# A change to a kernel

A Trainium2 kernel in raw Bass for eight cores. Each change is traced through the code before it is run; then its result is given, and at the end why.

## The inputs

From the reference program:

~~~python
D_MODEL = 1024
BATCH = 1
SEQ = 512
DEPTH = 1
CTX_LEN = 256
GRID_W = 64
A_HEADS = 8
A_DH = 64
A_DV = 2 * A_DH
A_WIDTH = A_HEADS * A_DV
H_HEADS = 8
H_DK = 128
H_DV = 128
H_WIDTH = H_HEADS * H_DV
CHUNK = 64
Q_BLOCK = 128
ROPE_BASE = 10000.0
EPS = 1e-6
IN_COLS = (
    ("attn_k", A_HEADS * 2 * A_DH),
    ("attn_v", A_WIDTH),
    ("hgrn_i", H_WIDTH),
    ("hgrn_f_fwd", H_HEADS * H_DK),
    ("hgrn_f_bwd", H_HEADS * H_DK),
    ("attn_q", A_HEADS * 2 * A_DH),
    ("hgrn_q", H_HEADS * H_DK),
    ("attn_z", A_WIDTH),
    ("hgrn_z", H_WIDTH),
    ("merge_gate", 2 * D_MODEL),
)
IN_WIDTH = (4 * A_HEADS * A_DH + A_WIDTH + H_WIDTH + 3 * H_HEADS * H_DK
            + A_WIDTH + H_WIDTH + 2 * D_MODEL)
kernel_name = "hybrid_diffattn_hgrn2_dit_layer"
_drawn_inputs = setup_inputs
def setup_inputs(seed: int = 0) -> dict:
    key = jax.random.key(seed)
    ks = jax.random.split(key, 24)
    D = D_MODEL
    def nrm(k, shape, s):
        return jax.random.normal(k, shape, jnp.float32) * s
    return {
        "x": nrm(ks[0], (BATCH, SEQ, D), 1.0),
        "c": nrm(ks[1], (BATCH, D), 1.0),
        "ctx": nrm(ks[2], (BATCH, CTX_LEN, D), 1.0),
        "c_ctx": nrm(ks[3], (D,), 1.0),
        "w_mod": nrm(ks[4], (DEPTH, D, 3 * D), D ** -0.5),
        "b_mod": nrm(ks[5], (DEPTH, 3 * D), 0.02),
        "norm_gain": 1.0 + nrm(ks[6], (DEPTH, D), 0.02),
        "w_in": nrm(ks[7], (DEPTH, D, IN_WIDTH), D ** -0.5),
        "q_norm_gain": 1.0 + nrm(ks[8], (DEPTH, A_DH), 0.02),
        "k_norm_gain": 1.0 + nrm(ks[9], (DEPTH, A_DH), 0.02),
        "lambda_q1": nrm(ks[10], (DEPTH, A_DH), 0.1),
        "lambda_k1": nrm(ks[11], (DEPTH, A_DH), 0.1),
        "lambda_q2": nrm(ks[12], (DEPTH, A_DH), 0.1),
        "lambda_k2": nrm(ks[13], (DEPTH, A_DH), 0.1),
        "subln_gain": 1.0 + nrm(ks[14], (DEPTH, A_DV), 0.02),
        "hgrn_lb_fwd": nrm(ks[15], (DEPTH + 1, H_HEADS * H_DK), 0.5),
        "hgrn_lb_bwd": nrm(ks[16], (DEPTH + 1, H_HEADS * H_DK), 0.5),
        "hgrn_norm_gain": 1.0 + nrm(ks[17], (DEPTH, H_DV), 0.02),
        "w_br_attn": nrm(ks[18], (DEPTH, A_WIDTH, D), A_WIDTH ** -0.5),
        "w_br_hgrn": nrm(ks[19], (DEPTH, H_WIDTH, D), H_WIDTH ** -0.5),
        "w_out": nrm(ks[20], (DEPTH, D, D), D ** -0.5),
    }
def setup_inputs(seed=0):
    import zlib
    import numpy as np
    out = dict(_drawn_inputs(seed))
    spreads = {}
    factors = {'b_mod': 3.099,
     'norm_gain': 7.153,
     'q_norm_gain': 8.0,
     'k_norm_gain': 8.0,
     'lambda_q1': 8.0,
     'lambda_q2': 4.428,
     'subln_gain': 8.0,
     'hgrn_lb_fwd': 8.0,
     'hgrn_lb_bwd': 8.0,
     'hgrn_norm_gain': 8.0}
    for name, (base, spread) in spreads.items():
        noise = np.random.default_rng([zlib.crc32(name.encode()), seed]).standard_normal(out[name].shape)
        drawn = base * np.exp(spread * noise) if base else spread * noise
        out[name] = jnp.asarray(drawn.astype(out[name].dtype))
    for name, factor in factors.items():
        out[name] = (out[name] * factor).astype(out[name].dtype)
    return out
~~~

## The kernel

This version passes the check below. Parts that the changes do not touch are left out, as marked.

~~~python
from contextlib import ExitStack
import concourse.bass as bass
from concourse import mybir
F32 = mybir.dt.float32
F32R = mybir.dt.float32r
I32 = mybir.dt.int32
ALU = mybir.AluOpType
ACT = mybir.ActivationFunctionType
AX = mybir.AxisListType
CORES = 8
P = 128
D = 1024
KB = D // P
# ... lines 14 to 16 left out
TOK = TL // CORES
# ... lines 18 to 20 left out
HEADS = 8
DH = 64
HO = HEADS * TOK
LEVELS = 6
UC = 256
RING = 3
SLOTS = 3
# ... lines 28 to 35 left out
for _n, _w in (("cc", 2 * KB), ("bm", 3 * KB), ("ng", KB), ("lb", 4 * HEADS), ("parts", 2), ("ident", P),
               ("gH", 1), ("gA", 1), ("gq", 1), ("gk", DH), ("sel", TOK), ("cosl", 4 * DH), ("sinl", 4 * DH),
               ("coso", TOK), ("sino", TOK), ("pairs", P), ("rot", P), ("mf", NEAR), ("mb", NEAR)):
    SMALL[_n] = slice(_at, _at + _w)
    _at += _w
SMALL_COLS = _at
SMALL_FIRST = SMALL["gH"].start
# ... lines 43 to 51 stand in the diff
        steps.append(what)
        while waiting:
            steps.append(("join",) + waiting.pop())
    def product():
        what = next(own)
        step("own", *what)
        waiting.append(what)
# ... lines 59 to 84 left out
    steps.append(("join",) + waiting.pop())
    return steps
STEPS = first_steps()
UNITS = list(MOD)
for _s in STEPS:
    if _s[0] in ("f", "b"):
        UNITS.append(_s)
    elif _s[0] == "own":
        UNITS.append(_s[1:])
# ... lines 94 to 122 stand in the diff
    def __call__(self, ins):
        self.n += 1
        ins.then_inc(self.sem, 1)
        self.eng.wait_ge(self.sem, self.n)
def hybrid_layer(nc, a, out):
    with ExitStack() as ctx:
        def sem(name):
            return ctx.enter_context(nc.semaphore(name))
        top = [(nc.sbuf_base + 63) // 64 * 64]
        def place(name, shape, dt=F32, offset=None):
            size = 4
            for d in shape[1:]:
                size *= d
            if offset is None:
                offset = top[0]
                top[0] += (size + 31) // 32 * 32
            return nc.alloc_sbuf_tensor_at(name, shape, dt, offset=offset)
        small = place("small", [P, SMALL_COLS])
        masks = place("masks", [TOK, LEVELS + 1, TOK], I32)
        wraw = [place(f"wraw{i}", [P, KB, UC]) for i in range(RING)]
# ... lines 143 to 151 stand in the diff
        modT = place("modT", [P, 2 * KB, 2])
        gatev = place("gatev", [P, KB])
        lbd = place("lbd", [P, 2, HEADS])
# ... lines 155 to 157 left out
        epsv, lamv, gqs, gAs, lame = (vecs[:, 0:1], vecs[:, 1:2], vecs[:, 2:3], vecs[:, 3:4], vecs[:, 4:6])
# ... lines 159 to 168 left out
        HT = top[0]
# ... lines 170 to 177 left out
        wraw_tail = place("wraw_tail", [P, KB, UC], offset=HT + 16384)
# ... lines 179 to 184 left out
        scans = top[0]
        KF_N, KB_N = NEAR + TC, NEAR + FAR + TC
        kf = place("kf", [P, 2, KF_N])
# ... lines 188 to 193 stand in the diff
        rotp = place("rotp", [P, 2 * UC], offset=scans + 12288)
        assert scans + 14336 <= top[0]
        ATh = place("ATh", [P, TILES, HO], F32R, offset=scans)
# ... lines 197 to 199 left out
        yHL = place("yHL", [P, KB, 2, TOK], F32R, offset=top[0] - 4096)
        A0 = top[0]
        AT = place("AT", [P, TILES, HO])
# ... lines 203 to 209 stand in the diff
        mH = place("mH", [P, HO], offset=A0 + 6144)
        yAL = place("yAL", [P, KB, 2, TOK], F32R, offset=A0 + 8192)
        mixQ = place("mixQ", [P, HO])
# ... lines 213 to 217 left out
        mHL = place("mHL", [P, KB, 2, TOK], F32R, offset=top[0] - 6144)
        KT = top[0]
        xt = place("xt", [P, TILES, D])
        qsq, qroot, qu, qcos, qsin, qr = (place(n, [P, HO], offset=KT + 2048 * i) for i, n in enumerate(
            ("qsq", "qroot", "qu", "qcos", "qsin", "qr")))
        gate_f = place("gate_f", [P, 2, HO], offset=KT + 12288)
# ... lines 224 to 234 stand in the diff
        cc = c["cc"].rearrange("p (k c) -> p k c", c=2)
        PS = ctx.enter_context(nc.psum_tensor("PS", [P, 8, 512], F32))
        ps = [PS[:, i, :] for i in range(8)]
        def two(i):
            return PS[:, i:i + 2, :].rearrange("p a b -> p (a b)")
# ... lines 240 to 247 stand in the diff
        dve_chain, act_chain, pool_chain = sem("dve_chain"), sem("act_chain"), sem("pool_chain")
# ... lines 249 to 263 left out
        u_ready, kn_ready = sem("u_ready"), sem("kn_ready")
# ... lines 265 to 271 stand in the diff
        gv_ready, o_copied = sem("gv_ready"), sem("o_copied")
        oss_ready, oroot_ready = sem("oss_ready"), sem("oroot_ready")
        y_ready, yh_ready, yl_ready = sem("y_ready"), sem("yh_ready"), sem("yl_ready")
# ... lines 275 to 283 left out
        def h_wait(eng, k):
            eng.wait_ge(h_lo, k + 1)
        def raw_wait(eng, n):
            eng.wait_ge(raw_in[RAW[n]], 16 * RAW[:n + 1].count(RAW[n]))
        def index(*unit):
            return UNITS.index(unit)
        def split_index(*unit):
            return SPLIT.index(index(*unit))
# ... lines 292 to 299 stand in the diff
                eng.wait_ge(kblk_ready, 3 * u + 3)
            elif what in ("f", "b"):
                eng.wait_ge(f_ready if what == "f" else b_ready, u + 1)
            else:
# ... lines 304 to 309 stand in the diff
            sp.dma_start(small[:, 0:SMALL_FIRST], a["small"][:, 0:SMALL_FIRST]).then_inc(small_in, 16)
            def tokens_load(i):
                sp.dma_start(xt[:, 2 * i:2 * i + 2, :],
                             a["tokens"][2 * i * P:(2 * i + 2) * P, :].rearrange("(t p) d -> p t d", p=P)
                             ).then_inc(x_in[i], 16)
            for n in range(len(UNITS)):
# ... lines 316 to 318 left out
                if before is not None:
                    if before in SPLIT:
                        lo_wait(sp, SPLIT.index(before))
                    elif before in PLAIN:
                        sp.wait_ge(plain_used, PLAIN.index(before) + 1)
# ... lines 324 to 330 stand in the diff
                    sp.dma_start(masks[:], a["masks"]).then_inc(masks_in, 16)
                    sp.dma_start(lamq[:], a["lam"].rearrange("p (i d) -> p i d", d=DH)).then_inc(lam_in, 16)
                if UNITS[n] == ("v", 0):
                    sp.wait_ge(hk_ready, 2 * TILES)
                    sp.dma_start(xo[:], a["x_own"]).then_inc(xo_in, 16)
            for i, ks in enumerate((slice(0, 6), slice(6, KB))):
                sp.wait_ge(out_ready, i + 1)
                sp.dma_start(out[:, ks, :],
                             mT[:].rearrange("p (k t) -> p k t", k=KB)[:, ks, :]).then_inc(out_done[i], 16)
            for i in range(2):
                sp.wait_ge(out_done[i], 16)
        @block.tensor
        def _(pe):
            mm = nc.tensor.matmul
# ... lines 345 to 348 left out
            def product(what, u, both):
                o = OWN.index((what, u))
                m = split_index(what, u)
                if (what, u) == ("hq", 0):
                    pe.wait_ge(own_ready, 1)
                lo_wait(pe, m)
                if o >= 2:
                    pe.wait_ge(prod_copied, o - 1)
                dst = ps[3 + o % 2][:, 0:UC]
                for k in range(KB):
                    mm(dst, both(k), split_buffer(m)[:, 0, k, :], start=(k == 0), stop=False)
                    last = mm(dst, both(k), split_buffer(m)[:, 1, k, :], start=False, stop=(k == KB - 1))
                last.then_inc(prod_ready, 1)
            def mod_product(u):
# ... lines 363 to 367 left out
                dst = ps[3 + o % 2][0:4, 0:UC]
# ... lines 369 to 373 left out
            def mod_join(u):
                o = OWN.index(("mod", u))
                pair = o // 2
                pe.wait_ge(prod_copied, o + 1)
                if pair >= 2:
                    pe.wait_ge(mod_final, pair - 1)
                rows = slice(0, 4)
                for cb in range(2):
                    j = 2 * (2 * (o % 2) + cb)
                    last = mm(ps[2 if pair % 2 else 7][:, j:j + 2], prod[rows, o % 2, cb * P:(cb + 1) * P],
                              c["parts"][rows, :], start=True, stop=True)
                last.then_inc(joined, 1)
# ... lines 386 to 406 stand in the diff
                              start=True, stop=True)
                last.then_inc(joined, 1)
            def own_h(k):
                return hown[:, k, :, :].rearrange("p a t -> p (a t)")
            def scan_values(u):
                n = index("i", u)
                raw_wait(pe, n)
                if u == 0:
                    pe.wait_ge(own_free, FINISHED.index("i"))
                for cb in range(2):
                    o = slice((2 * u + cb) * TOK, (2 * u + cb + 1) * TOK)
                    for k in range(KB):
                        last = mm(ps[7][:, o], wraw[RAW[n]][:, k, cb * P:(cb + 1) * P], sumH[:, k, o],
# ... lines 420 to 437 stand in the diff
                w = split_buffer(split_index("f", h))
# ... lines 439 to 442 left out
            def first_gate(k):
                if k == 0:
                    lo_wait(pe, split_index("f", 0))
                h_wait(pe, k)
                gate_f_block(0, k)
            def gate_f_logits(h):
                lo_wait(pe, split_index("f", h))
# ... lines 450 to 463 left out
            def scan_scores(h):
# ... lines 465 to 471 left out
                for t in range(TILES):
                    rows = slice(TOK, P) if t == 0 else slice(0, P)
                    dst = ps[6][rows, t * TOK:(t + 1) * TOK]
# ... lines 475 to 578 left out
            for i in range(2 * TILES):
                t, part = divmod(i, 2)
# ... lines 581 to 583 left out
                for k in range(KB):
                    src = hT[:, k, part, t * P:(t + 1) * P].bitcast(F32)
# ... lines 586 to 588 left out
                    key_transposes(10 + (i == 9))
# ... lines 590 to 597 stand in the diff
                last.then_inc(sum_ready, 1)
            def scores(h):
# ... lines 600 to 603 left out
                mm(ps[b + 1][:, 0:T - 512], qbd[:, h, :], kT[:, h, 512:T], start=True, stop=True).then_inc(s_ready, 1)
# ... lines 605 to 617 left out
            for d in range(KB):
                if d > 0:
                    scores(d)
                if d == 6:
                    pe.wait_ge(own_free, FINISHED.index("gv"))
                    pe.wait_ge(gacc_ready, 4)
                    for u in range(4):
                        for cb in range(2):
                            last = mm(ps[7][:, 2 * u + cb:2 * u + cb + 1], gacc[:, u, cb * P:(cb + 1) * P],
                                      ones[:, 0:1], start=True, stop=True)
                    last.then_inc(gv_ready, 1)
# ... lines 629 to 641 stand in the diff
            scan_values(1)
            pe.wait_ge(wTh_ready, HEADS)
            pe.wait_ge(wTl_ready, HEADS)
            for d in range(KB):
                token_sums(d, KB + d, wTh, wTl)
# ... lines 647 to 675 stand in the diff
            f = nc.scalar.activation
            def split_hi(m):
                n = SPLIT[m]
                w = P if UNITS[n][0] in ("f", "b") else UC
# ... lines 680 to 686 stand in the diff
                    split_wait(act, m - (SLOTS if m < FIRST_TAIL else len(wtail)))
                f(split_buffer(m)[:, 0, :, 0:w], raw_unit(n), ACT.Copy).then_inc(hi_ready, 1)
# ... lines 689 to 692 left out
            def prod_copy(what, u):
                o = OWN.index((what, u))
                rows = slice(0, 4 if what == "mod" else P)
# ... lines 696 to 706 stand in the diff
                act.wait_ge(x_in[i], 16)
                for t in (2 * i, 2 * i + 1):
                    link(f(sqx[:], xt[:, t, :], ACT.Square, accum_out=ssx[:, t:t + 1]))
                act.sem_inc(ssx_ready, 1)
            def xT_copy(t):
                act.wait_ge(xT_ready, t + 1)
                f(xnT[:, :, 0, t * P:(t + 1) * P], two(5 * (t % 2)).rearrange("p (k t) -> p k t", k=KB),
                  ACT.Copy).then_inc(xT_last, 1)
            def modulate(k):
# ... lines 716 to 720 left out
                src = xnT[:, k, 0, :]
                f(htmp[:, k % 4, 0:TL], src[:, 0:TL], ACT.Identity, scale=modT[:, KB + k, 0:1], bias=modT[:, k, 0:1])
                f(htmp[:, k % 4, TL:T], src[:, TL:T], ACT.Identity, scale=modT[:, KB + k, 1:2],
                  bias=modT[:, k, 1:2]).then_inc(h_ready, 1)
# ... lines 725 to 855 left out
            for t in range(TILES):
# ... lines 857 to 862 left out
                if t >= 2 and t < 5:
                    at = slice(2 * t - 4, 2 * t - 2)
                    f(ATh[:, at, :], AT[:, at, :], ACT.Copy).then_inc(ATh_ready, 1)
            def softmax_exp(h):
# ... lines 867 to 871 left out
                act.sem_inc(exp_ready, 1)
            def sum_copy(n):
                act.wait_ge(sum_ready, n + 1)
                if n == KB:
                    act.wait_ge(s_ready, HEADS)
# ... lines 877 to 884 stand in the diff
                  ACT.Copy).then_inc(wTh_ready, 1)
            for d in range(KB):
                softmax_exp(d)
                sum_copy(d)
# ... lines 889 to 933 stand in the diff
            v = nc.vector
            def bc(ap, shape):
                return ap.to_broadcast(shape)
            def split_lo(m):
                n = SPLIT[m]
                w = P if UNITS[n][0] in ("f", "b") else UC
# ... lines 940 to 949 stand in the diff
            v.memset(qbd[:], 0.0)
# ... lines 951 to 953 left out
            v.tensor_tensor(lbd[:], lbs[:, :, 1, :], lbs[:, :, 0, :], ALU.subtract).then_inc(lb_ready, 1)
# ... lines 955 to 957 left out
            v.tensor_tensor(ccs[:, :, 1, :], cc, ccs[:, :, 0, :].bitcast(F32), ALU.subtract).then_inc(sc_ready, 1)
# ... lines 959 to 1030 left out
            v.tensor_scalar(gAs[:], c["gA"], 1.0 - LAM_INIT, None, ALU.mult)
# ... lines 1032 to 1073 left out
            def by_head(ap):
                return ap.rearrange("p (h t) -> p h t", h=HEADS)
            def maps(ap):
                return ap.rearrange("p (g d) -> p g d", d=DH)
            def finish(what):
                dve.wait_ge(zsig_ready, ("hq", "zH", "zA").index(what) + 1)
                dst = hq if what == "hq" else zg[what]
# ... lines 1081 to 1176 left out
                v.tensor_scalar(cmat[:, h % 2, :], c["sel"], coef[:, h:h + 1], None, ALU.mult).then_inc(c_ready, 1)
# ... lines 1178 to 1193 left out
            for d in range(KB):
# ... lines 1195 to 1202 left out
                    gate_sums(us, range(k + 1, k + 4))
                elif d == 6:
# ... lines 1205 to 1254 stand in the diff
                if bank == 7:
                    dve.wait_ge(xo_in, 16)
                v.tensor_tensor(y, y, xo[:, ks, :], ALU.add).then_inc(out_ready, 1)
        @block.gpsimd
        def _(pool):
            link = Chain(pool, pool_chain)
            g = nc.gpsimd
# ... lines 1262 to 1277 stand in the diff
                rsqrt(rrx[:, 2 * i:2 * i + 2], ssx[:, 2 * i:2 * i + 2], 1.0 / D, rrx_ready)
# ... lines 1279 to 1286 left out
            def levels_start():
                pool.wait_ge(kp_ready, HEADS)
# ... lines 1289 to 1294 left out
            def level_join(l):
# ... lines 1296 to 1307 left out
                pool.sem_inc(levels_ready, 1)
            def key_rsqrt(i):
                pool.wait_ge(ssn_ready, i + 1)
                if i >= 2:
# ... lines 1312 to 1325 stand in the diff
                    pool.wait_ge(tables_in, 16)
# ... lines 1327 to 1331 left out
            for i in range(TILES // 2):
                pool.wait_ge(ATh_ready, i + 1)
# ... lines 1334 to 1342 stand in the diff
    q = CORES - 1 - r if turned else r
    first = q * TOK
    after = np.arange(first + TOK, TL // 2)
# ... lines 1346 to 1358 left out
def shape_constants():
# ... lines 1360 to 1368 left out
    sel = (j[:, None] % TOK == i[None, :]).astype(np.float32)
# ... lines 1370 to 1373 left out
    return masks, np.eye(P, dtype=np.float32), pairs, sel, rot
# ... lines 1375 to 1385 left out
def kernel(x, c, ctx, c_ctx, w_mod, b_mod, norm_gain, w_in, q_norm_gain, k_norm_gain, lambda_q1, lambda_k1, lambda_q2,
# ... lines 1387 to 1391 left out
    def rows(v):
        return np.tile(np.asarray(v).reshape(1, -1), (P, 1))
    x, ctx, w_in = np.asarray(x)[0], np.asarray(ctx)[0], np.asarray(w_in)[0]
    masks, ident, pairs, sel, rot = shape_constants()
# ... lines 1396 to 1440 left out
~~~

## The check

Each version is built for the chip and then run in the instruction-level simulator with its race detector on. The run must end, and the outputs must be finite and agree with the reference within bounds. A version can fail by a data race, a semaphore race, a deadlock, NaN or inf, wrong values, a read of memory that it has not written, or a refusal by the build. The simulator fills memory that was never written with NaN and refuses most reads of bytes that still belong to an earlier tile.

## Change 1, to the kernel above

~~~diff
--- before.py
+++ after.py
@@ -43,9 +43,9 @@
 def units_of(*names):
     return [(m, u) for m in names for u in range(D // UC)]
 MOD = [("mod", u) for i in range(D // UC) for u in (i, D // UC + i)]
-TAIL = units_of("v", "wbh", "wba", "wo")
+TAIL = units_of("wbh", "wba", "wo")
 OWN = MOD + units_of("hq", "q", "zH", "zA", "gA", "gH") + TAIL
-FINISHED = ("hq", "q", "zH", "zA", "gA", "gH", "gv", "i", "wbh", "wba", "wo")
+FINISHED = ("hq", "q", "zH", "zA", "gA", "gH", "gv", "i", "wbh", "wo")
 def first_steps():
     steps, waiting, own = [], [], iter(units_of("hq", "q", "zH", "zA", "gA", "gH"))
     def step(*what):
@@ -94,29 +94,29 @@
     elif _s[0] == "k" and _s[1] % 3 == 0:
         UNITS.append(("k", _s[1] // 3))
 UNITS += units_of("gv", "i")
-UNITS += TAIL
+UNITS += [("v", 0), ("wbh", 0), ("v", 1), ("v", 2), ("wbh", 1), ("v", 3), ("wbh", 2), ("wbh", 3)]
+UNITS += units_of("wba", "wo")
 GATES = ("f", "b")
 PACKED = [n for n, (m, u) in enumerate(UNITS) if m not in GATES]
-PLAIN = [n for n, (m, u) in enumerate(UNITS) if m == "i"]
+SCAN = D // UC
+PLAIN = [n for n, (m, u) in enumerate(UNITS) if m in ("i", "v")]
 SPLIT = [n for n, (m, u) in enumerate(UNITS) if m in ("f", "b", "k") or (m, u) in OWN]
 FIRST_TAIL = SPLIT.index(UNITS.index(TAIL[0]))
-RAW = []
+HOME = {("v", 0): RING, ("wba", 0): RING + 2, ("wba", 1): RING + 1, ("wo", 1): RING + 2, ("wo", 2): RING + 1}
+HOME.update({_unit: RING + 1 for _unit in units_of("wbh")})
+RAW, _turn = [], 0
 for _n, _unit in enumerate(UNITS):
-    _t = _n - (len(UNITS) - len(TAIL))
     if _unit in MOD:
         RAW.append((0, 1, 2, RING)[_n % 4])
-    elif _t >= 0 and _t % 4 == 3:
-        RAW.append(RING if _t == 3 else RING + 1)
+    elif _unit in HOME:
+        RAW.append(HOME[_unit])
     else:
-        RAW.append((_n - len(MOD) - max(_t, 0) // 4) % RING)
+        RAW.append(_turn % RING)
+        _turn += 1
 BEFORE = [max((m for m in range(n) if RAW[m] == RAW[n]), default=None) for n in range(len(UNITS))]
-def lower_on_pool(m):
-    what, u = UNITS[SPLIT[m]]
-    if m >= FIRST_TAIL:
-        return m - FIRST_TAIL in (2, 6, 8, 13)
-    return False
-LOWER = {True: [m for m in range(len(SPLIT)) if lower_on_pool(m)],
-         False: [m for m in range(len(SPLIT)) if not lower_on_pool(m)]}
+UNIT_BANK = (6, 5, 0, 1)
+HALF_BANK = (6, 5)
+NORM_BANK = (2, 1)
 class Chain:
     def __init__(self, eng, sem):
         self.eng, self.sem, self.n = eng, sem, 0
@@ -143,9 +143,7 @@
         prod = place("prod", [P, 2, UC])
         qbd = place("qbd", [P, HEADS, P])
         hq = place("hq", [P, HO])
-        HOWN = top[0]
         hown = place("hown", [P, KB, 2, TOK], F32R)
-        prod_v = place("prod_v", [P, 2, 2 * UC], offset=HOWN)
         zg = {"zH": place("zH_out", [P, HO]), "zA": place("zA_out", [P, HO]), "gH": hq,
               "gA": small[:, SMALL["pairs"].start:SMALL["pairs"].start + HO]}
         ones = place("ones", [P, P])
@@ -188,6 +186,7 @@
         kb = place("kb", [P, 2, KB_N])
         keep = place("keep", [P, KB_N])
         cum = place("cum", [P, KB_N + 1])
+        wraw_scan = place("wraw_scan", [P, KB, UC], offset=scans)
         raw2 = place("raw2", [P, 2, 2, 2 * UC], offset=scans)
         unit_k = place("unit_k", [P, 2 * UC], offset=scans + 8192)
         cosp = place("cosp", [P, 2 * UC], offset=scans + 10240)
@@ -203,7 +202,7 @@
         ATl = place("ATl", [P, TILES, HO], F32R, offset=A0)
         rms_diag = place("rms_diag", [P, TILES, P], offset=A0)
         ccs = place("ccs", [P, KB, 2, 2], F32R, offset=A0 + 3072)
-        wraw += [place("wraw_more", [P, KB, UC], offset=A0 + 4096), wraw_tail]
+        wraw += [place("wraw_more", [P, KB, UC], offset=A0 + 4096), wraw_scan, wraw_tail]
         yH = place("yH", [P, HO], offset=A0)
         yA = place("yA", [P, HO], offset=A0 + 2048)
         mT = place("mT", [P, HO], offset=A0 + 4096)
@@ -224,11 +223,9 @@
         gate_k = place("gate_k", [P, 2, HO], offset=KT + 16384)
         gate_q = place("gate_q", [P, 2, HO], offset=KT + 20480)
         kT = place("kT", [P, HEADS, T], offset=KT)
-        sumA = [place(f"sumA{k}", [P, HEADS, 2, TOK], F32R, offset=o) for k, o in enumerate(
-            [KT + 4096 * i for i in range(4)] + [scans + 4096 * i for i in range(3)] + [HT + 40960])]
+        sumA = place("sumA", [P, KB, HO], offset=KT)
         sq = place("sq", [P, HO], offset=KT + 16384)
         root = place("root", [P, HO], offset=KT + 18432)
-        oS = place("oS", [P, HO], offset=KT + 20480)
         assert top[0] <= nc.sbuf_usable_end, (top[0], nc.sbuf_usable_end)
         c = {n: small[:, s] for n, s in SMALL.items()}
         ident = c["ident"]
@@ -240,8 +237,8 @@
         small_in, tables_in, masks_in, xo_in, lam_in = (sem("small_in"), sem("tables_in"), sem("masks_in"), sem("xo_in"),
                                                         sem("lam_in"))
         x_in = [sem(f"x_in{i}") for i in range(TILES // 2)]
-        raw_in = [sem(f"raw_in{i}") for i in range(RING + 2)]
-        hi_ready, lo_pool, lo_dve = sem("hi_ready"), sem("lo_pool"), sem("lo_dve")
+        raw_in = [sem(f"raw_in{i}") for i in range(RING + 3)]
+        hi_ready, lo_ready = sem("hi_ready"), sem("lo_ready")
         plain_used, gacc_ready = sem("plain_used"), sem("gacc_ready")
         prod_ready, prod_copied = sem("prod_ready"), sem("prod_copied")
         joined, own_free = sem("joined"), sem("own_free")
@@ -265,7 +262,7 @@
         kT_ready, kT_copied = sem("kT_ready"), sem("kT_copied")
         ATh_ready, ATl_ready = sem("ATh_ready"), sem("ATl_ready")
         hk_ready, hkh_copied, hkl_copied = sem("hk_ready"), sem("hkh_copied"), sem("hkl_copied")
-        sum_ready, sum_copied, sum_lower = sem("sum_ready"), sem("sum_copied"), sem("sum_lower")
+        sum_ready, sum_copied = sem("sum_ready"), sem("sum_copied")
         s_ready, max_ready, exp_ready, c_ready = sem("s_ready"), sem("max_ready"), sem("exp_ready"), sem("c_ready")
         wT_ready, wTh_ready = sem("wT_ready"), sem("wTh_ready")
         wTl_ready, zsig_ready = sem("wTl_ready"), sem("zsig_ready")
@@ -292,8 +289,7 @@
         def split_buffer(m):
             return wsplit[m % SLOTS] if m < FIRST_TAIL else wtail[(m - FIRST_TAIL) % len(wtail)]
         def lo_wait(eng, m):
-            pool = lower_on_pool(m)
-            eng.wait_ge(lo_pool if pool else lo_dve, LOWER[pool].index(m) + 1)
+            eng.wait_ge(lo_ready, m + 1)
         def split_wait(eng, m):
             what, u = UNITS[SPLIT[m]]
             if what == "k":
@@ -304,6 +300,14 @@
                 eng.wait_ge(prod_ready, OWN.index((what, u)) + 1)
         def own_wait(eng, what):
             eng.wait_ge(joined, OWN.index((what, 3)) + 1)
+        def half_columns(i):
+            return slice(i * HO // 2, (i + 1) * HO // 2)
+        def half_blocks(i):
+            return slice(i * KB // 2, (i + 1) * KB // 2)
+        def unit_columns(u):
+            return slice(u * HO // 4, (u + 1) * HO // 4)
+        def unit_blocks(u):
+            return slice(2 * u, 2 * u + 2)
         block = ctx.enter_context(nc.Block())
         @block.sync
         def _(sp):
@@ -324,7 +328,7 @@
                     else:
                         sp.wait_ge(gacc_ready, UNITS[before][1] + 1)
                 if RAW[n] >= RING and n >= len(MOD):
-                    sp.wait_ge(sum_ready, KB if RAW[n] == RING else 2 * KB)
+                    sp.wait_ge(sum_ready, 2 * KB if RAW[n] == RING + 2 else KB)
                 sp.dma_start(raw_unit(n).rearrange("p k c -> p (k c)"), unit_source(n)).then_inc(raw_in[RAW[n]], 16)
                 if UNITS[n] == ("f", 0):
                     sp.dma_start(small[:, SMALL_FIRST:], a["small"][:, SMALL_FIRST:]).then_inc(tables_in, 16)
@@ -386,21 +390,18 @@
             def join(what, u):
                 o = OWN.index((what, u))
                 pe.wait_ge(prod_copied, o + 1)
-                if what == "v":
-                    for cb in range(2):
-                        j = 2 * u + cb
-                        for part in range(2):
-                            last = mm(ps[6][:, j * TOK:(j + 1) * TOK],
-                                      prod_v[:, o % 2, (2 * cb + part) * P:(2 * cb + part + 1) * P], c["sel"],
-                                      start=(part == 0), stop=(part == 1))
-                    last.then_inc(joined, 1)
-                    return
                 if (what, u) == ("hq", 0):
                     pe.wait_ge(mod_final, 4)
                     pe.wait_ge(tables_in, 16)
+                elif what == "wba":
+                    for cb in range(2):
+                        last = mm(ps[UNIT_BANK[u]][:, cb * TOK:(cb + 1) * TOK], prod[:, o % 2, cb * P:(cb + 1) * P],
+                                  c["sel"], start=True, stop=True)
+                    last.then_inc(joined, 1)
+                    return
                 elif u == 0:
                     pe.wait_ge(own_free, FINISHED.index(what))
-                dst = ps[6 if (what, u) == ("wo", 3) else 7]
+                dst = ps[2 if (what, u) == ("wo", 3) else 7]
                 for cb in range(2):
                     j = 2 * u + cb
                     last = mm(dst[:, j * TOK:(j + 1) * TOK], prod[:, o % 2, cb * P:(cb + 1) * P], c["sel"],
@@ -420,18 +421,17 @@
                                   start=(k == 0), stop=(k == KB - 1))
                 last.then_inc(plain_used, 1)
             def attention_values(u):
-                o = OWN.index(("v", u))
-                m = split_index("v", u)
-                lo_wait(pe, m)
-                pe.wait_ge(prod_copied, o - 1)
+                n = index("v", u)
+                raw_wait(pe, n)
                 for cb in range(2):
-                    dst = ps[3 + o % 2][:, cb * UC:(cb + 1) * UC].rearrange("p (a c) -> p a c", a=2)
+                    o = slice((2 * u + cb) * TOK, (2 * u + cb + 1) * TOK)
+                    at = slice((2 * (u % 2) + cb) * TOK, (2 * (u % 2) + cb + 1) * TOK)
                     for k in range(KB):
                         if u == 0 and cb == 0:
-                            pe.wait_ge(sum_lower, k + 1)
-                        last = mm(dst, sumA[k][:, 2 * u + cb, :, :].rearrange("p a t -> p (a t)"),
-                                  split_buffer(m)[:, :, k, cb * P:(cb + 1) * P], start=(k == 0), stop=(k == KB - 1))
-                last.then_inc(prod_ready, 1)
+                            pe.wait_ge(sum_copied, KB + k + 1)
+                        last = mm(ps[HALF_BANK[u // 2]][:, at], wraw[RAW[n]][:, k, cb * P:(cb + 1) * P], sumA[:, k, o],
+                                  start=(k == 0), stop=(k == KB - 1))
+                last.then_inc(plain_used, 1)
             def gate_f_block(h, k):
                 def toks(part):
                     return hT[:, k, part, :].rearrange("p (a b) -> p a b", b=TC)[:, 0::2, :]
@@ -590,8 +590,6 @@
             def token_sums(d, n, wt_h, wt_l):
                 if n >= 2:
                     pe.wait_ge(sum_copied, n - 1)
-                if n >= KB + 2:
-                    pe.wait_ge(sum_lower, n - KB - 1)
                 for t in range(TILES):
                     last = mm3(ps[n % 2], hk[:, d, 0, t, :], hk[:, d, 1, t, :], wt_h[:, t, :], wt_l[:, t, :],
                                t == 0, t == TILES - 1)
@@ -629,13 +627,35 @@
                 token_sums(d, d, ATh, ATl)
                 if d > 0:
                     weights_T(d - 1)
-            def norm_sums(n):
-                pe.wait_ge(o_copied, n + 1)
+            def scan_norm():
+                pe.wait_ge(o_copied, 1)
                 mm(ps[2], ones[:], sq[:], start=True, stop=True).then_inc(oss_ready, 1)
-            def keep_clock(n):
-                for _ in range(n):
-                    mm(ps[5], yAL[:, 0, :, :].rearrange("p a t -> p (a t)"),
-                       yAL[:, 0:4, :, :].rearrange("p k a t -> p (k a t)"), start=True, stop=True)
+            def attention_norm(i):
+                pe.wait_ge(o_copied, 2 + i)
+                if i == 0:
+                    pe.wait_ge(oroot_ready, 1)
+                mm(ps[NORM_BANK[i]][:, 0:HO // 2], ones[:], sq[:, half_columns(i)],
+                   start=True, stop=True).then_inc(oss_ready, 1)
+            def tail_product(what, u, k0=0, k1=KB):
+                src = {"wbh": yHL, "wba": yAL, "wo": mHL}[what]
+                o = OWN.index((what, u))
+                m = split_index(what, u)
+                if k0 == 0:
+                    lo_wait(pe, m)
+                    pe.wait_ge(prod_copied, o - 1)
+                dst = ps[3 + o % 2][:, 0:UC]
+                for k in range(k0, k1):
+                    if what == "wbh" and u == 0 and k == 0:
+                        pe.wait_ge(yl_ready, 1)
+                    elif what == "wba" and u == 0 and k % 4 == 0:
+                        pe.wait_ge(yl_ready, 2 + k // 4)
+                    elif what == "wo" and u == 0 and k % 2 == 0:
+                        pe.wait_ge(yl_ready, 4 + k // 2)
+                    both = src[:, k, :, :].rearrange("p a t -> p (a t)")
+                    mm(dst, both, split_buffer(m)[:, 0, k, :], start=(k == 0), stop=False)
+                    last = mm(dst, both, split_buffer(m)[:, 1, k, :], start=False, stop=(k == KB - 1))
+                if k1 == KB:
+                    last.then_inc(prod_ready, 1)
             pe.wait_ge(sum_copied, KB)
             scan_values(0)
             weights_T(HEADS - 1)
@@ -647,29 +667,40 @@
                 if d in (1, 3):
                     scan_values(d // 2 + 2)
                 if d == 5:
-                    norm_sums(0)
-            for u in range(4):
-                attention_values(u)
-                if u > 0:
-                    join("v", u - 1)
-            join("v", 3)
-            pe.wait_ge(yl_ready, 1)
-            for u in range(4):
-                product("wbh", u, lambda k: yHL[:, k, :, :].rearrange("p a t -> p (a t)"))
-                if u == 0:
-                    norm_sums(1)
-                else:
-                    join("wbh", u - 1)
+                    scan_norm()
+            tail_product("wbh", 0)
+            attention_values(0)
+            join("wbh", 0)
+            attention_values(1)
+            attention_values(2)
+            attention_norm(0)
+            attention_values(3)
+            tail_product("wbh", 1, 0, 4)
+            attention_norm(1)
+            tail_product("wbh", 1, 4, KB)
+            tail_product("wbh", 2)
+            join("wbh", 1)
+            tail_product("wbh", 3)
+            join("wbh", 2)
+            tail_product("wba", 0)
             join("wbh", 3)
-            for what, src, n in (("wba", yAL, 2), ("wo", mHL, 3)):
-                if what == "wo":
-                    keep_clock(16)
-                pe.wait_ge(yl_ready, n)
-                for u in range(4):
-                    product(what, u, lambda k: src[:, k, :, :].rearrange("p a t -> p (a t)"))
-                    if u > 0:
-                        join(what, u - 1)
-                join(what, 3)
+            tail_product("wba", 1)
+            join("wba", 0)
+            tail_product("wba", 2)
+            join("wba", 1)
+            tail_product("wba", 3)
+            join("wba", 2)
+            tail_product("wo", 0, 0, 6)
+            join("wba", 3)
+            tail_product("wo", 1, 0, 6)
+            tail_product("wo", 0, 6, KB)
+            tail_product("wo", 1, 6, KB)
+            tail_product("wo", 2)
+            join("wo", 0)
+            join("wo", 1)
+            tail_product("wo", 3)
+            join("wo", 2)
+            join("wo", 3)
         @block.scalar
         def _(act):
             link = Chain(act, act_chain)
@@ -680,7 +711,7 @@
                 raw_wait(act, n)
                 j = m - FIRST_TAIL
                 if j == 1:
-                    act.wait_ge(plain_used, len(PLAIN))
+                    act.wait_ge(plain_used, SCAN)
                 elif 0 <= j < len(wtail):
                     act.wait_ge(sum_ready, KB + {0: 3, 2: 6}.get(j, KB))
                 elif m >= SLOTS:
@@ -696,11 +727,7 @@
                 act.wait_ge(prod_ready, o + 1)
                 if o >= 2:
                     act.wait_ge(joined, o - 1)
-                if what == "v":
-                    dst, src = prod_v[:, o % 2, :], ps[3 + o % 2]
-                else:
-                    dst, src = prod[rows, o % 2, :], ps[3 + o % 2][rows, 0:UC]
-                f(dst, src, ACT.Copy).then_inc(prod_copied, 1)
+                f(prod[rows, o % 2, :], ps[3 + o % 2][rows, 0:UC], ACT.Copy).then_inc(prod_copied, 1)
             act.wait_ge(small_in, 16)
             f(modT[:, 0:KB, :], cc, ACT.Sigmoid).then_inc(sig_c, 1)
             def squares(i):
@@ -877,8 +904,7 @@
                 if n < KB:
                     f(sumH[:, n, :], ps[n % 2], ACT.Copy).then_inc(sum_copied, 1)
                 else:
-                    f(sumA[n - KB][:, :, 0, :], ps[n % 2].rearrange("p (h t) -> p h t", h=HEADS),
-                      ACT.Copy).then_inc(sum_copied, 1)
+                    f(sumA[:, n - KB, :], ps[n % 2], ACT.Copy).then_inc(sum_copied, 1)
             def wT_hi(h):
                 act.wait_ge(wT_ready, h + 1)
                 f(wTh[:, :, h * TOK:(h + 1) * TOK], ps[6][:, 0:TILES * TOK].rearrange("p (t q) -> p t q", q=TOK),
@@ -889,45 +915,73 @@
                 if d > 0:
                     wT_hi(d - 1)
             wT_hi(HEADS - 1)
-            def branch_copy(n, bank):
-                if n == 0:
-                    act.wait_ge(plain_used, len(PLAIN))
-                else:
-                    own_wait(act, "v")
-                f(sq[:], ps[bank], ACT.Square).then_inc(o_copied, 1)
-                f(oS[:], ps[bank], ACT.Copy)
-            def branch_root(n):
-                act.wait_ge(oss_ready, n + 1)
+            def scan_square():
+                act.wait_ge(plain_used, SCAN)
+                f(sq[:], ps[7], ACT.Square).then_inc(o_copied, 1)
+            def scan_root():
+                act.wait_ge(oss_ready, 1)
                 f(root[:], ps[2], ACT.Sqrt, scale=1.0 / P, bias=epsv[:, 0:1]).then_inc(oroot_ready, 1)
-            def upper(dst, src, n):
-                act.wait_ge(y_ready, n)
-                f(dst[:, :, 0, :], src[:].rearrange("p (k t) -> p k t", k=KB), ACT.Copy).then_inc(yh_ready, 1)
+            def scan_upper():
+                act.wait_ge(y_ready, 1)
+                f(yHL[:, :, 0, :], yH[:].rearrange("p (k t) -> p k t", k=KB), ACT.Copy).then_inc(yh_ready, 1)
+            def attention_square(i):
+                act.wait_ge(plain_used, SCAN + 2 * i + 2)
+                f(sq[:, half_columns(i)], ps[HALF_BANK[i]][:, 0:HO // 2], ACT.Square).then_inc(o_copied, 1)
+            def attention_root(i):
+                act.wait_ge(oss_ready, 2 + i)
+                f(root[:, half_columns(i)], ps[NORM_BANK[i]][:, 0:HO // 2], ACT.Sqrt, scale=1.0 / P,
+                  bias=epsv[:, 0:1]).then_inc(oroot_ready, 1)
+            def attention_upper(i):
+                act.wait_ge(y_ready, 2 + i)
+                f(yAL[:, half_blocks(i), 0, :], yA[:, half_columns(i)].rearrange("p (k t) -> p k t", t=TOK),
+                  ACT.Copy).then_inc(yh_ready, 1)
+            def merged_upper(u):
+                act.wait_ge(y_ready, 4 + u)
+                f(mHL[:, unit_blocks(u), 0, :], mT[:, unit_columns(u)].rearrange("p (k t) -> p k t", t=TOK),
+                  ACT.Copy).then_inc(yh_ready, 1)
+            def tail_hi(*unit):
+                split_hi(split_index(*unit))
             for d in range(KB):
                 sum_copy(KB + d)
                 if d == 2:
-                    split_hi(FIRST_TAIL)
+                    tail_hi("wbh", 0)
                 elif d == 4:
-                    branch_copy(0, 7)
-                    split_hi(FIRST_TAIL + 1)
+                    scan_square()
+                    tail_hi("wbh", 1)
                 elif d == 5:
-                    branch_root(0)
-                    split_hi(FIRST_TAIL + 2)
-            copies = {3: ["v0"], 4: ["v1"], 5: ["v2"], 6: ["v3"], 8: ["wbh1", "wbh2"], 9: ["wbh3"], 10: ["wba0"],
-                      11: ["wba1"], 13: ["wba2", "wba3"], 15: ["wo0", "wo1", "wo2", "wo3"]}
-            for j in range(3, len(TAIL)):
-                split_hi(FIRST_TAIL + j)
-                if j == 3:
-                    upper(yHL, yH, 1)
-                elif j == 7:
-                    branch_copy(1, 6)
-                    prod_copy("wbh", 0)
-                    branch_root(1)
-                elif j == 9:
-                    upper(yAL, yA, 2)
-                for unit in copies.get(j, ()):
-                    prod_copy(unit[:-1], int(unit[-1]))
-                if j == 13:
-                    upper(mHL, mT, 3)
+                    scan_root()
+                elif d == 6:
+                    scan_upper()
+                    tail_hi("wbh", 2)
+            tail_hi("wbh", 3)
+            prod_copy("wbh", 0)
+            tail_hi("wba", 0)
+            attention_square(0)
+            tail_hi("wba", 1)
+            attention_root(0)
+            attention_square(1)
+            attention_upper(0)
+            attention_root(1)
+            prod_copy("wbh", 1)
+            tail_hi("wba", 2)
+            prod_copy("wbh", 2)
+            attention_upper(1)
+            tail_hi("wba", 3)
+            prod_copy("wbh", 3)
+            tail_hi("wo", 0)
+            prod_copy("wba", 0)
+            tail_hi("wo", 1)
+            prod_copy("wba", 1)
+            merged_upper(0)
+            prod_copy("wba", 2)
+            merged_upper(1)
+            tail_hi("wo", 2)
+            prod_copy("wba", 3)
+            merged_upper(2)
+            merged_upper(3)
+            tail_hi("wo", 3)
+            for u in range(4):
+                prod_copy("wo", u)
         @block.vector
         def _(dve):
             link = Chain(dve, dve_chain)
@@ -940,10 +994,10 @@
                 dve.wait_ge(hi_ready, m + 1)
                 s = split_buffer(m)
                 v.tensor_tensor(s[:, 1, :, 0:w], raw_unit(n), s[:, 0, :, 0:w].bitcast(F32),
-                                ALU.subtract).then_inc(lo_dve, 1)
+                                ALU.subtract).then_inc(lo_ready, 1)
             def next_lo(*unit):
                 m = split_index(*unit) + SLOTS
-                if m < FIRST_TAIL and not lower_on_pool(m):
+                if m < FIRST_TAIL:
                     split_lo(m)
             v.memset(epsv[:], EPS)
             v.memset(ones[:], 1.0)
@@ -1205,50 +1259,71 @@
                     dve.wait_ge(gv_ready, 1)
                     v.tensor_tensor(gatev[:], ps[7][:, 0:KB], c["bm"][:, 2 * KB:3 * KB], ALU.add).then_inc(own_free, 1)
             wT_lo(HEADS - 1)
-            def branch_norm(n, dst, gain, z):
-                dve.wait_ge(oroot_ready, n + 1)
+            def scan_branch():
+                dve.wait_ge(oroot_ready, 1)
                 link(v.reciprocal(root[:], root[:]))
-                link(v.scalar_tensor_tensor(dst[:], oS[:], gain, root[:], ALU.mult, ALU.mult))
-                v.tensor_tensor(dst[:], dst[:], z[:], ALU.mult).then_inc(y_ready, 1)
-                if n == 0:
-                    dve.sem_inc(own_free, 1)
-            def lower(dst, src, n):
-                dve.wait_ge(yh_ready, n)
-                v.tensor_tensor(dst[:, :, 1, :], src[:].rearrange("p (k t) -> p k t", k=KB),
-                                dst[:, :, 0, :].bitcast(F32), ALU.subtract).then_inc(yl_ready, 1)
-            def sum_low(k):
-                dve.wait_ge(sum_copied, KB + k + 1)
-                v.tensor_tensor(sumA[k][:, :, 1, :], by_head(ps[k % 2]), sumA[k][:, :, 0, :].bitcast(F32),
-                                ALU.subtract).then_inc(sum_lower, 1)
-            first = FIRST_TAIL
-            for k in range(KB):
-                sum_low(k)
-                if k == 2:
-                    split_lo(first)
-                elif k == 4:
-                    split_lo(first + 1)
-                elif k == 5:
-                    branch_norm(0, yH, c["gH"], zg["zH"])
-            split_lo(first + 3)
-            lower(yHL, yH, 1)
-            for j in (4, 5, 7):
-                split_lo(first + j)
-            branch_norm(1, yA, gAs[:, 0:1], zg["zA"])
-            lower(yAL, yA, 2)
-            split_lo(first + 9)
-            own_wait(dve, "wbh")
-            v.tensor_tensor(mH[:], ps[7], zg["gH"][:], ALU.mult).then_inc(own_free, 1)
-            for j in (10, 11, 12):
-                split_lo(first + j)
-            own_wait(dve, "wba")
-            link(v.tensor_tensor(mT[:], ps[7], zg["gA"][:], ALU.mult))
-            dve.sem_inc(own_free, 1)
-            v.tensor_tensor(mT[:], mT[:], mH[:], ALU.add).then_inc(y_ready, 1)
-            lower(mHL, mT, 3)
-            for j in (14, 15):
-                split_lo(first + j)
-            for bank, ks in ((7, slice(0, 6)), (6, slice(6, KB))):
-                dve.wait_ge(joined, OWN.index(("wo", 3 if bank == 6 else 2)) + 1)
+                link(v.scalar_tensor_tensor(yH[:], ps[7], c["gH"], root[:], ALU.mult, ALU.mult))
+                dve.sem_inc(own_free, 1)
+                v.tensor_tensor(yH[:], yH[:], zg["zH"][:], ALU.mult).then_inc(y_ready, 1)
+            def scan_lower():
+                dve.wait_ge(yh_ready, 1)
+                v.tensor_tensor(yHL[:, :, 1, :], by_head(yH[:]), yHL[:, :, 0, :].bitcast(F32),
+                                ALU.subtract).then_inc(yl_ready, 1)
+            def attention_branch(i):
+                at = half_columns(i)
+                dve.wait_ge(oroot_ready, 2 + i)
+                link(v.reciprocal(root[:, at], root[:, at]))
+                link(v.scalar_tensor_tensor(yA[:, at], ps[HALF_BANK[i]][:, 0:HO // 2], gAs[:, 0:1], root[:, at],
+                                            ALU.mult, ALU.mult))
+                v.tensor_tensor(yA[:, at], yA[:, at], zg["zA"][:, at], ALU.mult).then_inc(y_ready, 1)
+            def attention_lower(i):
+                dve.wait_ge(yh_ready, 2 + i)
+                v.tensor_tensor(yAL[:, half_blocks(i), 1, :], yA[:, half_columns(i)].rearrange("p (k t) -> p k t", t=TOK),
+                                yAL[:, half_blocks(i), 0, :].bitcast(F32), ALU.subtract).then_inc(yl_ready, 1)
+            def scan_gated():
+                own_wait(dve, "wbh")
+                v.tensor_tensor(mH[:], ps[7], zg["gH"][:], ALU.mult).then_inc(own_free, 1)
+                dve.wait_ge(own_free, FINISHED.index("wbh") + 1)
+            def merge(u):
+                at = unit_columns(u)
+                dve.wait_ge(joined, OWN.index(("wba", u)) + 1)
+                link(v.tensor_tensor(mT[:, at], ps[UNIT_BANK[u]][:, 0:P], zg["gA"][:, at], ALU.mult))
+                v.tensor_tensor(mT[:, at], mT[:, at], mH[:, at], ALU.add).then_inc(y_ready, 1)
+            def merged_lower(u):
+                dve.wait_ge(yh_ready, 4 + u)
+                v.tensor_tensor(mHL[:, unit_blocks(u), 1, :], mT[:, unit_columns(u)].rearrange("p (k t) -> p k t", t=TOK),
+                                mHL[:, unit_blocks(u), 0, :].bitcast(F32), ALU.subtract).then_inc(yl_ready, 1)
+            def tail_lo(*unit):
+                split_lo(split_index(*unit))
+            tail_lo("wbh", 0)
+            tail_lo("wbh", 1)
+            scan_branch()
+            scan_lower()
+            tail_lo("wbh", 2)
+            tail_lo("wbh", 3)
+            tail_lo("wba", 0)
+            attention_branch(0)
+            tail_lo("wba", 1)
+            attention_lower(0)
+            attention_branch(1)
+            attention_lower(1)
+            tail_lo("wba", 2)
+            tail_lo("wba", 3)
+            scan_gated()
+            tail_lo("wo", 0)
+            merge(0)
+            merge(1)
+            merged_lower(0)
+            tail_lo("wo", 1)
+            merged_lower(1)
+            merge(2)
+            merge(3)
+            merged_lower(2)
+            merged_lower(3)
+            tail_lo("wo", 2)
+            tail_lo("wo", 3)
+            for bank, ks in ((7, slice(0, 6)), (2, slice(6, KB))):
+                dve.wait_ge(joined, OWN.index(("wo", 3 if bank == 2 else 2)) + 1)
                 y = by_head(mT[:])[:, ks, :]
                 link(v.tensor_tensor(y, by_head(ps[bank])[:, ks, :],
                                      bc(gatev[:, ks].unsqueeze(2), [P, ks.stop - ks.start, TOK]), ALU.mult))
@@ -1262,16 +1337,6 @@
             def rsqrt(dst, src, scale, done):
                 link(g.tensor_scalar(dst, src, scale, EPS, ALU.mult, ALU.add))
                 g.tensor_tensor(dst, dst, mhalf[:, 0:dst.shape[-1]], ALU.pow).then_inc(done, 1)
-            def split_lo(m):
-                n = SPLIT[m]
-                pool.wait_ge(hi_ready, m + 1)
-                s = split_buffer(m)
-                g.tensor_tensor(s[:, 1, :, :], wraw[RAW[n]][:], s[:, 0, :, :].bitcast(F32),
-                                ALU.subtract).then_inc(lo_pool, 1)
-            def next_lo(*unit):
-                m = split_index(*unit) + SLOTS
-                if m < FIRST_TAIL and lower_on_pool(m):
-                    split_lo(m)
             link(g.memset(mhalf[:], -0.5))
             for i in range(TILES // 2):
                 pool.wait_ge(ssx_ready, i + 1)
@@ -1312,14 +1377,10 @@
                     pool.wait_ge(u_ready, i - 1)
                 rsqrt(rrn[:, i % 2, :], ssn[:, i % 2, :], 1.0 / DH, rrn_ready)
             for what, *at in STEPS:
-                if what in ("f", "b", "own"):
-                    next_lo(what, *at) if what != "own" else next_lo(*at)
-                elif what == "k":
+                if what == "k":
                     if at[0] == 0:
                         levels_start()
                     key_rsqrt(*at)
-                    if at[0] % 3 == 2:
-                        next_lo("k", at[0] // 3)
                 elif what == "intra" and at[0] < LEVELS - 1:
                     level_join(at[0])
                 elif what == "qss":
@@ -1334,9 +1395,6 @@
                 at = slice(2 * i, 2 * i + 2)
                 g.tensor_tensor(ATl[:, at, :], AT[:, at, :], ATh[:, at, :].bitcast(F32),
                                 ALU.subtract).then_inc(ATl_ready, 1)
-            for m in range(FIRST_TAIL, len(SPLIT)):
-                if lower_on_pool(m):
-                    split_lo(m)
 def core_order(r):
     import numpy as np
     turned = r >= CORES // 2
~~~

### Trace

1. Hunks in order.
 - Unit lists: `v` leaves TAIL and OWN; "wba" leaves FINISHED.
 - UNITS tail reordered; HOME/RAW rebuilt; PLAIN includes v; pool lowering removed; UNIT_BANK, HALF_BANK, NORM_BANK added.
 - `prod_v` removed; `wraw_scan` added at scans; `sumA` becomes one fp32 tile at KT; `oS` removed.
 - Semaphores: `lo_pool`/`lo_dve` become `lo_ready`; `sum_lower` removed; `raw_in` grows to six.
 - sp: new `sum_ready` thresholds.
 - PE: wba joins go to banks 6, 5, 0, 1; attention values go to banks 6 and 5; tail reordered with `tail_product`.
 - ACT and DVE: tail rewritten in halves and quarters. Pool: lowering removed.

2. Raw slots. RING is 3, so `wraw` is [0, 1, 2, more=3, scan=4, tail=5]. Before the tail, 52 ring units have been taken (16 gates, 4 k, 24 own, 4 gv, 4 i), so `_turn` is 52. Tail slots: v0 3, wbh0 4, v1 1, v2 2, wbh1 4, v3 0, wbh2 4, wbh3 4, wba0 5, wba1 4, wba2 1, wba3 2, wo0 0, wo1 5, wo2 4, wo3 1. v1 follows i1 (`plain_used` 2), v2 follows i2 (3), v3 follows i3 (4), and wba2 follows v1 (6). PLAIN is i0..i3, v0..v3, the order PE increments in. This closes.

3. Does `wraw_scan` overwrite live bytes? It has 8*256*4 = 8192 bytes at scans, inside ATh (6*512*4 = 12288). wbh0 waits `sum_ready` KB, so the eight sums reading ATh are finished. v0 lands at A0+4096..A0+12288 over ATl under the same wait. yAL at A0+8192 is written only after `attention_square(0)` has waited `plain_used` 6, past v0's reader. These close.

4. `sumA` occupies KT..KT+16384, inside kT. The first copy passes `act.wait_ge(s_ready, HEADS)`, so the score matmuls have read kT. `sq` and `root` lie above it. `attention_values(0)` waits `sum_copied` 9..16 before reading. The operands are plain fp32, as in `scan_values`. Each head's columns form one complete accumulation group before the next begins, so clearing the bank's written bits, as the Trainium skill's PSUM page describes, loses no sum.

5. Banks. Bank 6 last held weights_T output, covered by `wTh_ready` and `wTl_ready` 8. The wba0 join enters bank 6 only after product wba0, which waits `yl_ready` 2 and 3; both attention branches have read banks 6 and 5 by then. `attention_norm(0)` waits `oroot_ready` 1 before overwriting bank 2. `attention_norm(1)` uses bank 1 after `sum_copied` 16. This closes. For bank 7, FINISHED gives wbh index 8 and wo index 9: `scan_branch` brings `own_free` to 8 and `scan_gated` to 9.

6. Split order. SPLIT's tail is wbh0..3, wba0..3, wo0..3. ACT `tail_hi` and DVE `tail_lo` both run it in that order, so `lo_ready` m+1 identifies unit m. The pool increments and their waits are both gone.

7. Is there a cycle at `tail_hi("wba", 1)`? It waits for the product of unit j - len(wtail). With four buffers that would be wbh1, whose `prod_ready` comes after `attention_norm(1)`, itself waiting on a square that ACT issues later. With five it would be wbh0, already done. The definition of `wtail` is left out, so this stays open and no verdict rests on it.

8. OWN numbers. MOD has 8 entries and the six own families 24, so wbh is 32..35, wba 36..39, wo 40..43. `joined` reaches 40 when the wba3 join completes. `yl_ready` increments on DVE: `scan_lower` 1, `attention_lower` 2 and 3, then `merged_lower(0)` 4, `(1)` 5, `(2)` 6, `(3)` 7.

9. Middle of the tail, assuming step 7 is passed. ACT `prod_copy("wba", 0)` gives `prod_copied` 37. PE runs product wba1 then join wba0, giving `joined` 37. DVE `merge(0)` proceeds. Product wba2 and join wba1 give 38, and `merge(1)` proceeds. `merged_upper(0)` waits `y_ready` 4, already reached; `merged_lower(0)` then brings `yl_ready` to 4. `merged_upper(1)` and `merged_lower(1)` bring it to 5. PE product wba3 and join wba2 give `joined` 39, and `merge(2)` proceeds.

10. Next on PE: `tail_product("wo", 0, 0, 6)`, and only afterwards `join("wba", 3)`. In the product, `elif what == "wo" and u == 0 and k % 2 == 0:` runs `pe.wait_ge(yl_ready, 4 + k // 2)`. Values: k=0 needs 4, k=2 needs 5, k=4 needs 6. The range 0..6 includes k=4, so PE needs `yl_ready` 6 before it reaches the wba3 join.

11. Can DVE supply 6? Its order after `merged_lower(1)` is `merge(2)`, `merge(3)`, `merged_lower(2)`, `merged_lower(3)`. `merge(3)` runs `dve.wait_ge(joined, OWN.index(("wba", 3)) + 1)`, which is `joined` 40. That increment belongs to `join("wba", 3)`, behind the PE wait for 6. The sixth `yl_ready` belongs to `merged_lower(2)`, behind the DVE wait for 40.

12. Could another increment break the cycle? `yl_ready` is incremented only in `scan_lower`, `attention_lower` and `merged_lower`, all on DVE; five come before this point. `joined` is incremented only by PE joins, and the 40th in OWN order is wba3's. ACT cannot help: it may copy wba3 and run `merged_upper(2)`, but neither touches these two semaphores. Each engine blocks on its own instruction stream, so PE stops at k=4 with `yl_ready` at 5 and DVE stops in `merge(3)` with `joined` at 39.

13. Remaining places. `wo1` waits `prod_copied` 40, which wba3's copy gives. The final output reads bank 7 for six blocks and bank 2 for two, matching join destinations wo0..2 and wo3. These are consistent but are never reached.

14. Weighing. Memory reuse, bank ownership and raw slots close on their waits. The possible stop of step 7 depends on a left-out line and would be a deadlock too. The cycle of steps 10 to 12 is certain on every schedule: PE waits for `merged_lower(2)` before joining wba3, and DVE waits for that join before `merged_lower(2)`. Forecast: the run deadlocks in the tail, before any output is stored.

Verdict before the run: it deadlocks (chance of passing: 3 in 100).

### Result

The version deadlocked.

~~~text
DeadlockException: Deadlock detected!
simulate(): machine quiescent with 5 timeline(s) still parked — deadlock:
  Core 0: PE waits for DVE, DVE waits for PE.
  Core 0: PE is stuck at I-3337 (EventSemaphore, just before kernel.py:655): yl_ready (Sem189) is 5 and must be >= 6. DVE I-5021 (TensorTensor, kernel.py:1294) would add 1, but comes 5 instructions after I-5016, where DVE is stuck; 1 more instruction would add to it.
  Core 0: DVE is stuck at I-5016 (EventSemaphore, just before kernel.py:1290): joined (Sem120) is 39 and must be >= 40. PE I-3344 (Matmult, kernel.py:398) would add 1, but comes 7 instructions after I-3337, where PE is stuck; 4 more instructions would add to it.
  Core 0: PL is stuck at I-5203 (EventSemaphore, just after kernel.py:1396): barrier_Pool_Activation_PE_DVE_SP_gather (Sem96) is 0 and must be >= 4. ACT I-5194 (Drain, just after kernel.py:730) would add 1, but comes 18 instructions after I-4141, where ACT is stuck; 3 more instructions would add to it.
  Core 0: ACT is stuck at I-4141 (EventSemaphore, just before kernel.py:940): y_ready (Sem187) is 6 and must be >= 7. DVE I-5019 (TensorTensor, kernel.py:1291) would add 1, but comes 3 instructions after I-5016, where DVE is stuck.
  Core 0: SP is stuck at I-297 (EventSemaphore, just before kernel.py:342): out_ready (Sem190) is 0 and must be >= 1. DVE I-5032 (TensorTensor, kernel.py:1332) would add 1, but comes 16 instructions after I-5016, where DVE is stuck; 1 more instruction would add to it.
~~~

## Trying a fix

Steps 10 to 12 found this cycle: PE holds at `yl_ready` 5 of 6, DVE at `joined` 39 of 40. The repair can supply the sixth `yl_ready` before `merge(3)`; moving `merged_lower(2)` forward keeps PE's early start on `wo`.

~~~diff
--- before.py
+++ after.py
@@ -1318,6 +1318,6 @@
             merged_lower(1)
             merge(2)
+            merged_lower(2)
             merge(3)
-            merged_lower(2)
             merged_lower(3)
             tail_lo("wo", 2)
~~~

`merge(2)` lets ACT raise `yh_ready` to 6, so `merged_lower(2)` supplies `yl_ready` 6 without the last join. PE then finishes k=4 and 5, joins wba3 and releases `merge(3)`. The later `wo` copies and joins close by count. The patch adds no increment and changes no total. A hidden race or wrong value in the rewritten tail remains possible, notably if `mHL` overlaps `yAL` through the left-out placements. A pass is the likelier result. Chance of passing: 85 in 100.

The patched version passed the check.

The run confirms that the simulated kernel ends with correct outputs; the patched version was not run on a chip. The patch cures the cycle. It gives up `merge(3)` ahead of `merged_lower(2)`, so `merge(3)` now also waits behind ACT's `merged_upper(2)`. PE's early start on `wo` stays. Issuing `join("wba", 3)` before block k = 4 was another place. The forecast's `mHL` and `yAL` risk rested on left-out placements.

## Why change 1 failed

The deciding rule comes from the code: a wait holds everything behind it in its engine's stream, so two engines must not each keep the other's missing increment behind their own wait.

Before the change, PE issued `join("wba", 3)` before its single `yl_ready` wait for `wo`, and DVE lowered `mT` once, after all the wba joins.

A chip would hang too (not run): the Trainium skill's page on debugging hangs names an unsatisfiable set of semaphore waits as a usual cause.

The trace in hindsight. The forecast was right. Steps 10 to 12 decided it and hold.

Step 7 rested on the left-out definition of `wtail` and left a possible earlier stop open. The first result settles it: PE got past the wbh and wba products, so ACT did not stop at `tail_hi("wba", 1)`. ACT in fact reached the wait of `merged_upper(3)`, which fits step 12's remark that it could run `merged_upper(2)`. The patched version keeps that split order and does not stop there. The 52 in step 2 and the closing of bank 5 in step 5 partly rest on left-out lines.

Step 13 called the later `wo` copies and output reads consistent but unreached. The patched version reaches them and passes.

To carry over. When a matmul accumulation is split so that part of it moves ahead of a join, list the waits for every k in the early range and follow each awaited count through the other engine's stream. None may lie behind a wait that only the postponed join satisfies.
